# A change to a kernel

A Trainium2 kernel in Tile for eight cores. Each change is traced through the code before it is run; then its result is given, and at the end why.

## The inputs

From the reference program:

~~~python
D_MODEL = 2048
BATCH = 1
SEQ = 256
DEPTH = 1
N_MIXERS = 2
EPS = 1e-6
ML_HEADS = 8
ML_DQK = 128
ML_DV = 256
ML_CHUNK = 64
GATE_CAP = 15.0
SW_HEADS = 32
SW_KV_HEADS = 4
SW_HEAD_DIM = 64
SW_WINDOW = 128
SW_BLOCK = 128
D_FF = 5632
CONV_WIDTH = 3
kernel_name = "hybrid_mlstm_swa_convffn_adaln"
_drawn_inputs = setup_float32
def setup_float32(seed: int = 0) -> dict:
    key = jax.random.key(0)
    ks = jax.random.split(key, 24)
    D, F = D_MODEL, D_FF
    H = ML_HEADS
    ml_in = 2 * H * ML_DQK + 2 * H * ML_DV + 2 * H
    sw_in = (SW_HEADS + 2 * SW_KV_HEADS) * SW_HEAD_DIM
    def nrm(k, shape, scale):
        return jax.random.normal(k, shape, jnp.float32) * scale
    f_bias = jnp.linspace(3.0, 6.0, H, dtype=jnp.float32)
    gate_bias = jnp.concatenate([nrm(ks[4], (H,), 0.1), f_bias + nrm(ks[5], (H,), 0.1)])
    return {
        "x": nrm(ks[0], (BATCH, SEQ, D), 1.0),
        "c": nrm(ks[1], (BATCH, D), 1.0),
        "l0_w_mod": nrm(ks[2], (D, 6 * D), 0.5 * D ** -0.5),
        "l0_b_mod": nrm(ks[3], (6 * D,), 0.01),
        "l0_w_in": nrm(ks[6], (D, ml_in), D ** -0.5),
        "l0_gate_bias": gate_bias,
        "l0_h_norm": 1.0 + nrm(ks[7], (H * ML_DV,), 0.02),
        "l0_w_out": nrm(ks[8], (H * ML_DV, D), (H * ML_DV) ** -0.5),
        "l0_w_up": nrm(ks[9], (D, 2 * F), D ** -0.5),
        "l0_conv_w": nrm(ks[10], (CONV_WIDTH, 2 * F), CONV_WIDTH ** -0.5),
        "l0_conv_b": nrm(ks[11], (2 * F,), 0.01),
        "l0_w_down": nrm(ks[12], (F, D), F ** -0.5),
        "l1_w_mod": nrm(ks[13], (D, 6 * D), 0.5 * D ** -0.5),
        "l1_b_mod": nrm(ks[14], (6 * D,), 0.01),
        "l1_w_qkv": nrm(ks[15], (D, sw_in), D ** -0.5),
        "l1_q_norm": 1.0 + nrm(ks[16], (SW_HEAD_DIM,), 0.02),
        "l1_k_norm": 1.0 + nrm(ks[17], (SW_HEAD_DIM,), 0.02),
        "l1_sinks": nrm(ks[18], (SW_HEADS,), 1.0),
        "l1_w_out": nrm(ks[19], (SW_HEADS * SW_HEAD_DIM, D), (SW_HEADS * SW_HEAD_DIM) ** -0.5),
        "l1_w_up": nrm(ks[20], (D, 2 * F), D ** -0.5),
        "l1_conv_w": nrm(ks[21], (CONV_WIDTH, 2 * F), CONV_WIDTH ** -0.5),
        "l1_conv_b": nrm(ks[22], (2 * F,), 0.01),
        "l1_w_down": nrm(ks[23], (F, D), F ** -0.5),
    }
def setup_float32(seed=0):
    import zlib
    import numpy as np
    out = dict(_drawn_inputs(seed))
    spreads = {}
    factors = {'l0_b_mod': 4.938, 'l0_h_norm': 78.974, 'l0_conv_b': 87.613}
    for name, (base, spread) in spreads.items():
        noise = np.random.default_rng([zlib.crc32(name.encode()), seed]).standard_normal(out[name].shape)
        drawn = base * np.exp(spread * noise) if base else spread * noise
        out[name] = __import__('jax').numpy.asarray(drawn.astype(out[name].dtype))
    for name, factor in factors.items():
        out[name] = (out[name] * factor).astype(out[name].dtype)
    return out
def setup_inputs():
    return {k: jnp.asarray(v).astype(jnp.bfloat16) for k, v in setup_float32(0).items()}
~~~

## The kernel

This version passes the check below.

~~~python
import concourse.bass as bass
import concourse.tile as tile
from concourse import mybir
from concourse.libnrt import PhysicalAddress, get_dma_mask_from_physical, logical_to_physical_core_id
from concourse.masks import make_identity
BF = mybir.dt.bfloat16
F32 = mybir.dt.float32
ACT = mybir.ActivationFunctionType
ALU = mybir.AluOpType
D = 2048
S = 256
NH = 8
DK = 128
DV = 256
FF = 5632
FC = FF // 8
KT = D // 128
EPS = 1e-6
CAP = 15.0
GROUPS = [list(range(8))]
def input_shard_spec():
    return {}
def kernel(tc, ins, outs):
    nc = tc.nc
    with nc.allow_non_contiguous_dma(reason="per-core column slices"), nc.allow_low_precision(
        reason="bf16 operands"
    ):
        _body(tc, nc, ins, outs[0])
def _body(tc, nc, ins, out):
    x_d = ins["x"]
    w_mod = ins["l0_w_mod"]
    w_in = ins["l0_w_in"]
    w_out = ins["l0_w_out"]
    w_up = ins["l0_w_up"]
    w_down = ins["l0_w_down"]
    pe, act, dve, pool, sp = nc.tensor, nc.scalar, nc.vector, nc.gpsimd, nc.sync
    ET = mybir.EngineType
    with (
        tc.sbuf_pool(name="per", bufs=1) as per,
        tc.sbuf_pool(name="wk", bufs=2) as wk,
        tc.sbuf_pool(name="wmp", bufs=3) as wmp,
        tc.psum_pool(name="pm", bufs=5) as pm,
        tc.psum_pool(name="pt", bufs=3) as pt,
        tc.manual_schedule(engines={ET.PE, ET.Activation, ET.DVE, ET.Pool, ET.SP}),
    ):
        def P(shape, dt, name):
            return per.tile(shape, dt, name=name)
        ev0 = P([128, 8, 20], F32, "ev0")
        ev1 = [P([128, 8, 2, 128], BF, f"ev1_{h}") for h in range(2)]
        U = 129
        NU = 2 * U + 2
        ev2 = P([128, 2, 8, NU], BF, "ev2")
        PIECES = [(0, 0, 256), (1, 0, 128), (1, 128, 128)]
        ev3 = [P([128, 8, n], BF, f"ev3_{i}") for i, (_, _, n) in enumerate(PIECES)]
        ev4 = [P([128, 8, 256], BF, f"ev4_{t}") for t in range(2)]
        qkx = P([128, 3, S], BF, "qkx")
        shared = [ev0, qkx, *ev1, ev2, *ev3, *ev4]
        history = []
        last = [4]
        held = []
        def load(dst, src, depth=4):
            depth = last[0] = max(depth, last[0] - 1)
            i = sp.dma_start(out=dst, in_=src)
            while held:
                tc.add_manual_dep(i.ins, held.pop(), mybir.DependencyInfo(
                    mybir.DependencyClass.Sync, mybir.DependencyReason.DATA), reason="let an exchange go first")
            if len(history) >= depth:
                tc.add_manual_dep(i.ins, history[-depth], mybir.DependencyInfo(
                    mybir.DependencyClass.Sync, mybir.DependencyReason.DATA), reason="bounded load queue")
            history.append(i.ins.name)
        c16 = P([16, 128], BF, "c16")
        act.dma_start(out=c16[:], in_=ins["c"][0, :].rearrange("(k p) -> k p", p=128))
        xr = per.tile([128, 2, D], BF, name="xr", tag="big8")
        def load_x(t):
            for h in range(2):
                load(xr[:, t, h * 1024:(h + 1) * 1024], x_d[0, t * 128:(t + 1) * 128, h * 1024:(h + 1) * 1024])
        load_x(0)
        load_x(1)
        pid = nc.partition_id(engines=[ET.SP, ET.Pool, ET.DVE])
        act.preload_act_table_set("natural_log_exp_and_others")
        wmod_v = w_mod.rearrange("(k p) (s n) -> p k s n", p=128, s=6)
        def load_mod_part(w, seg, k, end, step):
            while k < end:
                n = KT - k if KT - k == 4 else step
                load(w[:, k:k + n, :], wmod_v[:, k:k + n, seg, bass.ds(pid * 256, 256)])
                k += n
        def load_mod(seg, step=4, end=KT):
            w = wmp.tile([128, KT, 256], BF, name=f"wm{seg}", tag="wm")
            load_mod_part(w, seg, 0, end, step)
            return w
        wsc1 = load_mod(1)
        wsh1 = load_mod(0)
        idb = P([128, 128], BF, "idb")
        make_identity(nc, idb[:])
        st = P([14, 128], BF, "st")
        pool.dma_start(out=st[0:12, :], in_=ins["l0_b_mod"].rearrange("(s n) -> s n", s=6)[:, bass.ds(pid * 256, 256)]
                       .rearrange("s (j p) -> s j p", p=128))
        pool.dma_start(out=st[12:14, :], in_=ins["l0_h_norm"][bass.ds(pid * 256, 256)].rearrange("(j p) -> j p", p=128))
        gb = P([128, 2], BF, "gb")
        pool.dma_start(out=gb[:], in_=ins["l0_gate_bias"].rearrange("(a h) -> a h", h=8)[:, bass.ds(pid, 1)]
                       .rearrange("a h -> (a h)").partition_broadcast(128))
        win_v = w_in.rearrange("(k p) n -> p k n", p=128)
        mine0 = P([128, 20], F32, "mine0")
        pool.dma_start(out=mine0[:, 4:20].bitcast(BF).rearrange("p (k n) -> p k n", k=2),
                       in_=win_v[:, bass.ds(pid * 2, 2), 6144:6160])
        xs = P([128, 2, 256], BF, "xs")
        for t in range(2):
            pool.tensor_copy(xs[:, t, :], xr[:, t, bass.ds(pid * 256, 256)])
        epst = P([128, 1], F32, "epst")
        dve.memset(epst[:], EPS)
        idf = P([128, 128], F32, "idf")
        make_identity(nc, idf[:])
        maskT = P([128, 128], BF, "maskT")
        dve.memset(maskT[:], 0.0)
        pool.affine_select(out=maskT[:], in_=maskT[:], compare_op=ALU.is_ge, fill=-30000.0,
                           base=0, pattern=[[1, 128]], channel_multiplier=-1)
        tri = P([128, 128], BF, "tri")
        dve.memset(tri[:], 1.0)
        pool.affine_select(out=tri[:], in_=tri[:], compare_op=ALU.is_ge, fill=0.0,
                           base=0, pattern=[[1, 128]], channel_multiplier=-1)
        zer = P([128, 512], BF, "zer")
        dve.memset(zer[:], 0.0)
        win = per.tile([128, KT * 784], BF, name="win", tag="win")
        wqk = win[:, KT * 16:KT * 272].rearrange("p (k n) -> p k n", k=KT)
        wv = win[:, KT * 272:KT * 528].rearrange("p (k n) -> p k n", k=KT)
        wo = win[:, KT * 528:KT * 784].rearrange("p (k n) -> p k n", k=KT)
        qk0 = (pid // 2) * 256 + (pid % 2) * 1024
        def load_qk(k0, k1):
            for k in range(k0, k1, 2):
                load(wqk[:, k:k + 2, :], win_v[:, k:k + 2, bass.ds(qk0, 256)], 7)
        load_qk(0, 10)
        wout = P([128, KT, 256], BF, "wout")
        wu = P([128, 2, KT, 512], BF, "wu")
        wuc = P([128, 2, KT, 256], BF, "wuc")
        wup_v = w_up.rearrange("(k p) (a n) -> p k a n", p=128, a=2)
        def load_up(c, a, chunks):
            for k, n in chunks:
                dst = wu[:, a, k:k + n, c * 256:(c + 1) * 256] if c < 2 else wuc[:, a, k:k + n, :]
                load(dst, wup_v[:, k:k + n, a, bass.ds(pid * FC + min(c * 256, FC - 256), 256)])
        wd = per.tile([128, 6, D], BF, name="wd", tag="win")
        def load_rest():
            for c in range(3):
                for a in range(2):
                    if c or a:
                        load_up(c, a, [(k, 4) for k in range(0, KT, 4)])
            for k in range(5):
                for h in range(2):
                    w = D // 2
                    load(wd[:, k, h * w:(h + 1) * w], w_down[bass.ds(pid * FC + k * 128, 128), h * w:(h + 1) * w])
            for lo in (0, 64):
                load(wd[lo:lo + 64, 5, :], w_down[bass.ds(pid * FC + 640, 64), :])
            return load_mod(5)
        v1 = P([128, 2, 256], BF, "v1")
        aT = P([128, 6, S], BF, "aT")
        onesb = P([128, 1], BF, "onesb")
        onesbb = P([128, 128], BF, "onesbb")
        negf = P([1, 128], BF, "negf")
        with tc.collective(replica_groups=GROUPS, shared_outs=[b[:] for b in shared], sems=14) as cc:
            sems = list(cc.sems)
            def exchange(dst, src, pattern, rearrange=False):
                sem = sems.pop(0)
                kw = dict(rearrange=pattern) if rearrange else dict(repeat=pattern)
                cc.remote_dma_broadcast_einops(dst, src, remote_sem=sem, **kw)
                cc.wait_inc(sem, 16, acquire=[dst])
            def point_to_point(target, dst, src, engines):
                sem = sems.pop(0)
                for arm in tc.SwitchCoreId([ET.Pool], n=512):
                    rank = arm.logical % 8
                    to = logical_to_physical_core_id(arm.logical - rank + target(rank), arm.node_id_4, trn_type="TRN2")
                    mask, n = 0, 0
                    for e in range(16):
                        if n < engines and get_dma_mask_from_physical(arm.pa.phys, to) >> e & 1:
                            mask, n = mask | 1 << e, n + 1
                    assert n == engines
                    pa = PhysicalAddress.from_phys(to, node_id=arm.node_id_4)
                    cc.remote_dma(dst(rank), src(rank), remote_sem=sem, pid=pa.pnc, routing_id=pa.rid, dma_engine_mask=mask)
                return sem
            pc = pt.tile([128, 16], BF, name="pc", tag="t")
            pe.transpose(pc[:], c16[:], idb[0:16, 0:16])
            ce = wk.tile([128, 16], F32, name="ce")
            act.activation(ce[:], pc[:], ACT.Exp, scale=-1.0)
            dve.tensor_scalar(ce[:], ce[:], 1.0, None, ALU.add)
            dve.reciprocal(ce[:], ce[:])
            sc = P([128, 16], BF, "sc")
            scf = P([128, 16], F32, "scf")
            dve.tensor_tensor(scf[:], ce[:], pc[:], ALU.mult)
            dve.tensor_copy(sc[:], scf[:])
            dve.memset(onesb[:], 1.0)
            dve.memset(onesbb[:], 1.0)
            dve.memset(negf[:], -1.0)
            xnT = P([128, KT, S], BF, "xnT")
            def warm(n):
                pw = pt.tile([128, 512], F32, name="pw", tag="t")
                for _ in range(n):
                    pe.matmul(pw[:], idb[:], zer[:], start=True, stop=True)
            def gemv_start(w):
                ps = [pt.tile([128, 1], F32, name="pg", tag="t") for _ in range(2)]
                for g in range(4):
                    gemv_part(ps, w, g)
                return ps
            def gemv_part(ps, w, g):
                for j in range(2):
                    for k in range(4 * g, 4 * g + 4):
                        pe.matmul(ps[j][:], w[:, k, j * 128:(j + 1) * 128], sc[:, k:k + 1], start=k == 0, stop=k == KT - 1)
            def gemv_end(ps, dst, seg):
                for j in range(2):
                    b = cols[:, seg * 2 + j:seg * 2 + j + 1]
                    if j:
                        act.activation(dst[:, j:j + 1], ps[j][:], ACT.Identity, bias=b)
                    else:
                        i = dve.tensor_scalar(dst[:, j:j + 1], ps[j][:], b, None, ALU.add)
                return i.ins.name
            def gemv(w, dst, seg, psum=pt):
                ps = psum.tile([128, 2], F32, name="pg", tag="t" if psum is pt else "m")
                for j in range(2):
                    for k in range(KT):
                        pe.matmul(ps[:, j:j + 1], w[:, k, j * 128:(j + 1) * 128], sc[:, k:k + 1], start=k == 0, stop=k == KT - 1)
                return dve.tensor_tensor(dst, ps[:], cols[:, seg * 2:seg * 2 + 2], ALU.add).ins.name
            def squares(t):
                ss = wk.tile([128, 2], F32, name="ss")
                for h in range(2):
                    junk = xnT[:, 12:16, :].rearrange("p k t -> p (k t)")
                    act.activation(junk, xr[:, t, h * 1024:(h + 1) * 1024], ACT.Square, accum_out=ss[:, h:h + 1])
                return ss
            def root(ss):
                s1 = wk.tile([128, 1], F32, name="s1")
                dve.tensor_tensor(s1[:], ss[:, 0:1], ss[:, 1:2], ALU.add)
                act.activation(s1[:], s1[:], ACT.Ln, scale=1.0 / D, bias=epst[:])
                act.activation(s1[:], s1[:], ACT.Exp, scale=-0.5)
                return s1
            def normalise(t, h, s1):
                dve.tensor_scalar(xr[:, t, h * 512:(h + 1) * 512], xr[:, t, h * 512:(h + 1) * 512], s1[:], None, ALU.mult)
            def trans(t, k):
                px = pt.tile([128, 4, 128], BF, name="px", tag="t")
                for i in range(4):
                    pe.transpose(px[:, i, :], xr[:, t, (k + i) * 128:(k + i + 1) * 128], idb[:])
                return px
            def evac_x(t, g, px, eng=dve):
                dst = xnT[:, 4 * g:4 * g + 4, t * 128:(t + 1) * 128]
                if eng is act:
                    act.activation(dst, px[:], ACT.Copy)
                else:
                    dve.tensor_copy(dst, px[:])
            cols = P([128, 14], F32, "cols")
            pst = pt.tile([128, 14], BF, name="pst", tag="t")
            warm(6)
            pe.transpose(pst[:], st[:], idb[0:14, 0:14])
            s1 = root(squares(0))
            dve.tensor_copy(cols[:], pst[:])
            dve.tensor_scalar(cols[:, 2:4], cols[:, 2:4], 1.0, None, ALU.add)
            dve.tensor_scalar(cols[:, 8:10], cols[:, 8:10], 1.0, None, ALU.add)
            ss1 = squares(1)
            for g in range(4):
                normalise(0, g, s1)
            pxs0 = []
            for g in range(4):
                pxs0.append(trans(0, 4 * g))
                if g == 2:
                    s1 = root(ss1)
                if g > 0:
                    evac_x(0, g - 1, pxs0[g - 1])
            for g in range(4):
                normalise(1, g, s1)
                if g == 0:
                    evac_x(0, 3, pxs0[3])
            pg0 = gemv_start(wsc1)
            pg1 = [pm.tile([128, 1], F32, name="pg", tag="m") for _ in range(2)]
            for g in range(3):
                evac_x(1, g, trans(1, 4 * g), act if g == 1 else dve)
                if g == 0:
                    gemv_end(pg0, mine0[:, 2:4], 1)
                gemv_part(pg1, wsh1, g)
            gemv_part(pg1, wsh1, 3)
            last_mod = gemv_end(pg1, mine0[:, 0:2], 0)
            evac_x(1, 3, trans(1, 12))
            warm(3)
            exchange(ev0[:], mine0[:], "R p f -> S p R f")
            held.append(last_mod)
            load_qk(10, KT)
            for k in range(0, KT, 4):
                load(wv[:, k:k + 4, :], win_v[:, k:k + 4, bass.ds(2048 + pid * 256, 256)])
            for k in range(0, KT, 4):
                load(wo[:, k:k + 4, :], win_v[:, k:k + 4, bass.ds(4096 + pid * 256, 256)])
            wout_v = w_out.rearrange("(k p) n -> p k n", p=128)
            for k, n in ((0, 3), (3, 3), (6, 3), (9, 3), (12, 4)):
                load(wout[:, k:k + n, :], wout_v[:, k:k + n, bass.ds(pid * 256, 256)], 5)
            wmg1 = load_mod(2)
            wsc2 = load_mod(4, 3, 12)
            ccol = P([44, 128], BF, "ccol")
            pool.memset(ccol[:], 0.0)
            for j in range(4):
                src = (ins["l0_conv_w"][j] if j < 3 else ins["l0_conv_b"]).rearrange("(a f) -> a f", a=2)
                r0 = j * 11
                pool.dma_start(out=ccol[r0:r0 + 10, :], in_=src[:, bass.ds(pid * FC, 640)].rearrange("a (t p) -> a t p", p=128))
                pool.dma_start(out=ccol[r0 + 10:r0 + 11, :], in_=src[:, bass.ds(pid * FC + 640, 64)])
            hmT = xnT
            def modulate(eng, dst, src, k):
                r, j = k // 2, k % 2
                if eng is act:
                    act.activation(dst, src, ACT.Identity, scale=ev0[:, r, 2 + j:3 + j], bias=ev0[:, r, j:j + 1])
                else:
                    eng.tensor_scalar(dst, src, ev0[:, r, 2 + j:3 + j], ev0[:, r, j:j + 1], ALU.mult, ALU.add)
            pgt = [pt.tile([128, 16], F32, name=f"pgt{t}", tag="t") for t in range(2)]
            pq = [pm.tile([128, S], F32, name=f"pq{a}", tag="m") for a in range(2)]
            for k in range(KT):
                modulate(act if k % 3 == 2 else dve, hmT[:, k, :], xnT[:, k, :], k)
                for t in range(2):
                    pe.matmul(pgt[t][:], hmT[:, k, t * 128:(t + 1) * 128], ev0[:, k // 2, 4 + k % 2 * 8:12 + k % 2 * 8].bitcast(BF), start=k == 0, stop=k == KT - 1)
                for a in range(2):
                    pe.matmul(pq[a][:], wqk[:, k, a * 128:(a + 1) * 128], hmT[:, k, :], start=k == 0, stop=k == KT - 1)
            gq = P([128, 2, 2], F32, "gq")
            for t in range(2):
                dve.tensor_tensor(gq[:, t, :], pgt[t][:].rearrange("p (a h) -> p a h", a=2)[:, :, bass.ds(pid, 1)]
                                  .rearrange("p a h -> p (a h)"), gb[:], ALU.add)
            act.activation(qkx[:, 0, :], pq[0][:], ACT.Copy, scale=DK ** -0.25)
            dve.tensor_scalar(qkx[:, 2, :], pq[1][:], DK ** -0.25, None, ALU.mult)
            swap = point_to_point(lambda rank: rank ^ 1, lambda rank: qkx[:, 1, :], lambda rank: qkx[:, 2 - 2 * (rank & 1), :], 16)
            cc.wait_inc(swap, 16, acquire=[qkx[:, 1, :]])
            pv = [pm.tile([128, 256], F32, name=f"pv{t}", tag="m") for t in range(2)]
            def v_proj(u0, u1):
                for k in range(2 * u0, 2 * u1):
                    for t in range(2):
                        pe.matmul(pv[t][:], hmT[:, k, t * 128:(t + 1) * 128], wv[:, k, :], start=k == 0, stop=k == KT - 1)
            v_proj(0, 4)
            gf = gq[:].rearrange("p t c -> p (t c)")
            ge = P([128, 4], F32, "ge")
            act.activation(ge[:], gf, ACT.Exp, scale=-2.0 / CAP)
            dve.tensor_scalar(ge[:], ge[:], 1.0, None, ALU.add)
            dve.reciprocal(ge[:], ge[:])
            gc = P([128, 2, 2], F32, "gc")
            dve.tensor_scalar(gc[:].rearrange("p t c -> p (t c)"), ge[:], 2 * CAP, -CAP, ALU.mult, ALU.add)
            ef = P([128, 2], F32, "ef")
            act.activation(ef[:], gc[:, :, 1], ACT.Exp, scale=-1.0)
            nlf = P([128, 2], F32, "nlf")
            act.activation(nlf[:], ef[:], ACT.Ln, bias=1.0)
            pcs = pt.tile([128, 2], F32, name="pcs", tag="t")
            nlp = P([128, 2, 2], BF, "nlp")
            dve.tensor_copy(nlp[:, 0, :], nlf[:])
            dve.tensor_tensor(nlp[:, 1, :], nlf[:], nlp[:, 0, :], ALU.subtract)
            for i in range(2):
                pe.matmul(pcs[:], tri[:], nlp[:, i, :], start=i == 0, stop=False)
            for i in range(2):
                pe.matmul(pcs[:, 1:2], onesbb[:], nlp[:, i, 0:1], start=False, stop=i == 1)
            acol = P([128, 2], F32, "acol")
            dve.tensor_tensor(acol[:], pcs[:], gc[:, :, 0], ALU.add)
            nF = P([128, 2], F32, "nF")
            dve.tensor_copy(nF[:], pcs[:])
            v_proj(4, 6)
            qT = P([128, S], BF, "qT")
            kT = P([128, S], BF, "kT")
            dve.tensor_copy(qT[:], qkx[:, bass.ds(pid % 2, 1), :].rearrange("p a t -> p (a t)"))
            dve.tensor_copy(kT[:], qkx[:, bass.ds(pid % 2 + 1, 1), :].rearrange("p a t -> p (a t)"))
            psc = pm.tile([128, 3, 128], F32, name="psc", tag="m")
            TS = ((0, 0), (1, 0), (1, 1))
            par = pt.tile([1, 256], F32, name="par", tag="t")
            for t in range(2):
                pe.transpose(par[:, t * 128:(t + 1) * 128], acol[:, t:t + 1], idf[:])
            mrow = P([1, 256], BF, "mrow")
            dve.tensor_tensor_scan(out=mrow[:], data0=zer[0:1, 0:256], data1=par[:], initial=0.0, op0=ALU.max, op1=ALU.max)
            v_proj(6, 7)
            for i, (t, s) in enumerate(TS):
                pe.matmul(psc[:, i, :], kT[:, s * 128:(s + 1) * 128], qT[:, t * 128:(t + 1) * 128], start=True, stop=True)
            v_proj(7, 8)
            for t in range(2):
                act.activation(v1[:, t, :], pv[t][:], ACT.Copy)
            dms = {}
            for t, s in TS:
                pdm = pt.tile([128, 128], F32, name="pdm", tag="t")
                if s == t:
                    pe.matmul(pdm[:], idb[:], maskT[:], start=True, stop=False)
                pe.matmul(pdm[:], negf[:], mrow[:, t * 128:(t + 1) * 128], start=s != t, stop=True)
                dm = P([128, 128], F32, f"dm{t}{s}")
                act.activation(dm[:], pdm[:], ACT.Exp, bias=acol[:, s:s + 1])
                dms[t, s] = dm
            po = [pm.tile([128, 2, 128], F32, name="po", tag="m")]
            def o_proj(t, u0, u1):
                for u in range(u0, u1):
                    j, k = u // KT, u % KT
                    pe.matmul(po[t][:, j, :], wo[:, k, j * 128:(j + 1) * 128], hmT[:, k, t * 128:(t + 1) * 128],
                              start=k == 0, stop=k == KT - 1)
            o_proj(0, 0, 8)
            pcl = pt.tile([128, 2, 2], BF, name="pcl", tag="t")
            for t in range(2):
                pe.transpose(pcl[:, t, 0:1], mrow[:, t * 128:(t + 1) * 128], idb[0:1, 0:1])
            ptl = {}
            for i, (t, s) in enumerate(TS):
                w = P([128, 128], BF, f"ptl{t}{s}")
                dve.tensor_tensor(w[:], dms[t, s][:], psc[:, i, :], ALU.mult)
                ptl[t, s] = w
            em = P([128, 2], F32, "em")
            dve.tensor_tensor(em[:], nF[:], pcl[:, :, 0], ALU.subtract)
            act.activation(em[:], em[:], ACT.Exp)
            o_proj(0, 8, 16)
            pn = [pm.tile([128, 256], F32, name=f"pn{t}", tag="m") for t in range(2)]
            pden = pt.tile([128, 2], F32, name="pden", tag="t")
            ssq = P([128, 2], F32, "ssq")
            for t in range(2):
                for s in range(t + 1):
                    pe.matmul(pden[:, t:t + 1], ptl[t, s][:], onesb[:], start=s == 0, stop=s == t)
            for t in range(2):
                for s in range(t + 1):
                    pe.matmul(pn[t][:], ptl[t, s][:], v1[:, s, :], start=s == 0, stop=s == t)
            o_proj(0, 16, 32)
            rd = P([128, 2], F32, "rd")
            dve.scalar_tensor_tensor(rd[:], pden[:], -1.0, em[:], ALU.mult, ALU.max)
            dve.tensor_tensor(rd[:], rd[:], pden[:], ALU.max)
            dve.scalar_tensor_tensor(rd[:], rd[:], EPS, rd[:], ALU.mult, ALU.mult)
            msq = P([128, 2], F32, "msq")
            def head_norm(t):
                jk = wk.tile([128, 256], BF, name="jk")
                act.activation(jk[:], pn[t][:], ACT.Square, accum_out=ssq[:, t:t + 1])
                act.activation(msq[:, t:t + 1], ssq[:, t:t + 1], ACT.Ln, scale=1.0 / DV, bias=rd[:, t:t + 1])
                act.activation(msq[:, t:t + 1], msq[:, t:t + 1], ACT.Exp, scale=-0.5)
                og = wk.tile([128, 256], BF, name="og")
                dve.tensor_scalar(og[:], pn[t][:], msq[:, t:t + 1], None, ALU.mult)
                return og
            last_turn = []
            def turn(og):
                pog = pt.tile([128, 2, 128], BF, name="pog", tag="t")
                for j in range(2):
                    pe.transpose(pog[:, j, :], og[:, j * 128:(j + 1) * 128], idb[:])
                w = wk.tile([128, 2, 128], BF, name="ogT")
                for j in range(2):
                    i = dve.tensor_scalar(w[:, j, :], pog[:, j, :], cols[:, 12 + j:13 + j], None, ALU.mult)
                last_turn.append(i.ins.name)
                return w
            def gate(t):
                eo = wk.tile([128, 2, 128], F32, name="eo")
                act.activation(eo[:], po[t][:], ACT.Exp, scale=-1.0)
                act.activation(eo[:], eo[:], ACT.Ln, bias=1.0)
                sg = wk.tile([128, 2, 128], BF, name="sgo")
                act.activation(sg[:], eo[:], ACT.Exp, scale=-1.0)
                return sg
            def send_o(t, ogT, sg):
                o1 = P([128, 2, 128], BF, f"o1_{t}")
                i = dve.tensor_tensor(o1[:], ogT[:], sg[:], ALU.mult)
                exchange(ev1[t][:], o1[:], "R p j f -> S p R j f")
                return i.ins.name
            xsT = P([128, 2, S], BF, "xsT")
            pxs = pt.tile([128, 2, S], BF, name="pxs", tag="t")
            for j in range(2):
                for t in range(2):
                    pe.transpose(pxs[:, j, t * 128:(t + 1) * 128], xs[:, t, j * 128:(j + 1) * 128], idb[:])
            po.append(pm.tile([128, 2, 128], F32, name="po", tag="m"))
            og0 = head_norm(0)
            sg0 = gate(0)
            o_proj(1, 0, 6)
            ogT0 = turn(og0)
            send_o(0, ogT0, sg0)
            held.append(last_turn[0])
            load_mod_part(wsc2, 4, 12, KT, 4)
            dve.tensor_copy(xsT[:], pxs[:])
            og1 = head_norm(1)
            g1 = P([128, 2], F32, "g1")
            sc2 = P([128, 2], F32, "sc2")
            o_proj(1, 6, 32)
            gemv(wmg1, g1[:], 2)
            ogT1 = turn(og1)
            sg1 = gate(1)
            held.append(send_o(1, ogT1, sg1))
            wsh2 = load_mod(3, 4, 8)
            ccols = P([128, 44], F32, "ccols")
            pcc = pt.tile([128, 44], BF, name="pcc", tag="t")
            pe.transpose(pcc[:], ccol[:], idb[0:44, 0:44])
            dve.tensor_copy(ccols[:], pcc[:])
            wsum = P([128, 11], F32, "wsum")
            dve.tensor_tensor(wsum[:], ccols[:, 0:11], ccols[:, 11:22], ALU.add)
            dve.tensor_tensor(wsum[:], wsum[:], ccols[:, 22:33], ALU.add)
            warm(1)
            def cw(tap, ft):
                return ccols[:, tap * 11 + ft:tap * 11 + ft + 1]
            x1T = [P([128, 2, 128], F32, f"x1T{t}") for t in range(2)]
            hf = [P([128, NU], BF, f"hf{t}") for t in range(2)]
            dve.memset(hf[0][:, 0:2 * U].rearrange("p (j n) -> p j n", j=2)[:, :, 128], 0.0)
            x1 = [P([128, 256], F32, f"x1_{t}") for t in range(2)]
            py = []
            def w_out_proj(t, j, k0=0, k1=KT):
                if j == 0 and k0 == 0:
                    py.append([pm.tile([128, 128], F32, name="py", tag="m") for _ in range(2)])
                for k in range(k0, k1):
                    pe.matmul(py[t][j][:], wout[:, k, j * 128:(j + 1) * 128], ev1[t][:, k // 2, k % 2, :],
                              start=k == 0, stop=k == KT - 1)
            def residual_sum(t):
                sq = wk.tile([128, 2, 128], BF, name="sq")
                prs = pt.tile([128, 1], F32, name="prs", tag="t")
                for j in range(2):
                    dve.scalar_tensor_tensor(x1T[t][:, j, :], py[t][j][:], g1[:, j:j + 1],
                                             xsT[:, j, t * 128:(t + 1) * 128], ALU.mult, ALU.add)
                    act.activation(sq[:, j, :], x1T[t][:, j, :], ACT.Square)
                sqs[t] = (sq, prs)
            sqs = {}
            def scale_hf(t):
                dve.tensor_scalar(hf[t][:, 0:128], x1T[t][:, 0, :], sc2[:, 0:1], None, ALU.mult)
                act.activation(hf[t][:, U:U + 128], x1T[t][:, 1, :], ACT.Copy, scale=sc2[:, 1:2])
            def squares_sum(t):
                sq, prs = sqs[t]
                for j in range(2):
                    pe.matmul(prs[:], sq[:, j, :], onesb[:], start=j == 0, stop=j == 1)
                return dve.tensor_copy(hf[t][:, 2 * U:2 * U + 2].bitcast(F32), prs[:]).ins.name
            def send_hf(t, after):
                held.append(after)
                exchange(ev2[:, t].bitcast(F32), hf[t][:].bitcast(F32), "R p f -> S p R f")
            def residual(t):
                pxx = pt.tile([128, 256], F32, name="pxx", tag="t")
                for j in range(2):
                    pe.transpose(pxx[:, j * 128:(j + 1) * 128], x1T[t][:, j, :], idf[:])
                act.activation(x1[t][:], pxx[:], ACT.Copy)
            rb = P([128, S], F32, "rb")
            def rstd():
                tot = wk.tile([128, 2], F32, name="tot")
                dve.reduce_sum(tot[:], ev2[:, :, :, 2 * U:2 * U + 2].bitcast(F32), axis=mybir.AxisListType.XY)
                act.activation(tot[:], tot[:], ACT.Ln, scale=1.0 / D, bias=epst[:])
                act.activation(tot[:], tot[:], ACT.Exp, scale=-0.5)
                dg = wk.tile([128, 2, S], BF, name="dg", bufs=1)
                for t in range(2):
                    c = slice(t * 128, (t + 1) * 128)
                    dve.tensor_scalar(dg[:, 0, c], idf[:], tot[:, t:t + 1], None, ALU.mult)
                    dve.scalar_tensor_tensor(dg[:, 1, c], idf[:], tot[:, t:t + 1], dg[:, 0, c], ALU.mult, ALU.subtract)
                return dg
            def spread(dg):
                prb = pt.tile([128, S], F32, name="prb", tag="t")
                for i in range(2):
                    pe.matmul(prb[:], onesbb[:], dg[:, i, :], start=i == 0, stop=i == 1)
                act.activation(rb[:], prb[:], ACT.Copy)
            w_out_proj(0, 0)
            w_out_proj(0, 1)
            residual_sum(0)
            gemv(wsc2, sc2[:], 4)
            scale_hf(0)
            send_hf(0, squares_sum(0))
            load_mod_part(wsh2, 3, 8, KT, 4)
            load_up(0, 0, [(0, 4), (4, 4), (8, 4)])
            w_out_proj(1, 0)
            w_out_proj(1, 1)
            residual_sum(1)
            scale_hf(1)
            residual(0)
            squares_sum(1)
            residual(1)
            warm(4)
            send_hf(1, gemv_end(gemv_start(wsh2), hf[1][:, 0:258].rearrange("p (j n) -> p j n", j=2)[:, :, 128], 3))
            load_up(0, 0, [(12, 4)])
            wmg2 = load_rest()
            wux = P([128, KT, 2, 64], BF, "wux")
            zz = [P([128, 2 + S], BF, f"zz{ft}") for ft in range(11)]
            bs = P([128, 11], F32, "bs")
            pus = {}
            gates = {}
            acs = {}
            def weights(ft, k):
                if ft == 10:
                    return wux[:, k].rearrange("p a n -> p (a n)")
                a, i = ft // 5, ft % 5
                return wu[:, a, k, i * 128:(i + 1) * 128] if i < 4 else wuc[:, a, k, 64:192]
            def mm_up(ft, k):
                pe.matmul(pus[ft][:], weights(ft, k), ev2[:, :, k // 2, (k % 2) * U:(k % 2) * U + U],
                          start=k == 0, stop=k == KT - 1)
            def mm_up_half(ft, t, k):
                pe.matmul(halves[ft][t][:], weights(ft, k), ev2[:, t, k // 2, (k % 2) * U:(k % 2) * U + U],
                          start=k == 0, stop=k == KT - 1)
            def new_up(ft, pool=pm):
                pus[ft] = pool.tile([128, 2, U], F32, name="pu", tag="m" if pool is pm else "t")
            halves = {}
            def evac(ft):
                z = zz[ft]
                if ft in halves:
                    for t in range(2):
                        dve.tensor_tensor(z[:, 2 + t * 128:130 + t * 128], halves[ft][t][:, 0:128],
                                          rb[:, t * 128:(t + 1) * 128], ALU.mult)
                    sh = halves[ft][1][:, 128:129]
                else:
                    dve.tensor_tensor(z[:, 2:258].rearrange("p (t n) -> p t n", t=2), pus[ft][:, :, 0:128],
                                      rb[:].rearrange("p (t n) -> p t n", t=2), ALU.mult)
                    sh = pus[ft][:, 1, 128:129]
                ac = wk.tile([128, S], F32, name="ac", bufs=4)
                acs[ft] = ac
                act.activation(bs[:, ft:ft + 1], sh, ACT.Identity, scale=wsum[:, ft:ft + 1], bias=cw(3, ft))
                act.activation(z[:, 0:2], sh.to_broadcast([128, 2]), ACT.Copy, scale=-1.0)
                act.activation(ac[:], z[:, 2:258], ACT.Identity, scale=cw(2, ft), bias=bs[:, ft:ft + 1])
            def tap(ft, i):
                z, ac = zz[ft], acs[ft]
                dve.scalar_tensor_tensor(ac[:], z[:, i:i + S], cw(i, ft), ac[:], ALU.mult, ALU.add)
            def gate_of(ft):
                r = slice(64, 128) if ft == 10 else slice(0, 128)
                sg = P([128, S], BF, f"sg{ft}")
                act.activation(sg[r, :], acs[ft][0:r.stop - r.start, :], ACT.Silu)
                gates[ft] = sg
            def product(ft):
                ac = acs[ft]
                if ft < 10:
                    dve.tensor_tensor(aT[:, ft - 5, :], gates[ft - 5][:], ac[:], ALU.mult)
                else:
                    for lo in (0, 64):
                        dve.tensor_tensor(aT[lo:lo + 64, 5, :], gates[10][64:128, :], ac[64:128, :], ALU.mult)
            convs = []
            products = []
            def finish_conv(between=lambda: None):
                ft = convs.pop(0) if convs else None
                if ft is not None:
                    tap(ft, 1)
                between()
                if ft is not None:
                    tap(ft, 0)
                    if ft < 5 or ft == 10:
                        gate_of(ft)
                while products:
                    product(products.pop(0))
                if ft is not None and ft >= 5:
                    products.append(ft)
            g2 = P([128, 2], F32, "g2")
            g2p = P([128, 2, 2], BF, "g2p")
            g2b = P([128, 256], F32, "g2b")
            def g2_gemv():
                gemv(wmg2, g2[:], 5, pm)
                dve.tensor_copy(g2p[:, 0, :], g2[:])
                dve.tensor_tensor(g2p[:, 1, :], g2[:], g2p[:, 0, :], ALU.subtract)
            def g2_spread():
                pgb = pm.tile([128, 256], F32, name="pgb", tag="m")
                for j in range(2):
                    for i in range(2):
                        pe.matmul(pgb[:, j * 128:(j + 1) * 128], g2p[:, i, j:j + 1].to_broadcast([128, 128]), idb[:],
                                  start=i == 0, stop=i == 1)
                dve.tensor_copy(g2b[:], pgb[:])
            def extra(eng, a, k0, k1):
                for k in range(k0, k1, 4):
                    eng.tensor_copy(wux[:, k:k + 4, a], wuc[:, a, k:k + 4, 192:256])
            for ft in (0, 1):
                halves[ft] = [pm.tile([128, U], F32, name="pu", tag="m") for _ in range(2)]
            for t, k0, k1 in ((0, 0, 12), (1, 0, 12), (0, 12, 16), (1, 12, 16)):
                if (t, k0) == (0, 12):
                    dg = rstd()
                    act.preload_act_table_set("silu_and_others")
                for k in range(k0, k1):
                    for ft in (0, 1):
                        mm_up_half(ft, t, k)
            for ft in (5, 6):
                new_up(ft, pt)
            for k in range(KT):
                for ft in (5, 6):
                    mm_up(ft, k)
                if k == 1:
                    spread(dg)
            for ft in (0, 1):
                evac(ft)
                convs.append(ft)
            finish_conv()
            finish_conv()
            for ft in (5, 6):
                evac(ft)
                convs.append(ft)
            finish_conv()
            for ft in (2, 3, 7, 8, 4, 9, 10):
                if ft == 4:
                    extra(pool, 0, 0, 16)
                if ft == 9:
                    extra(dve, 1, 0, 16)
                new_up(ft)
                for k in range(KT):
                    mm_up(ft, k)
                finish_conv(lambda: evac(ft))
                convs.append(ft)
            while convs or products:
                finish_conv()
            part_ = per.tile([128, 2 * D], BF, name="part", tag="big8")
            part, o = [], 0
            for _, _, n in PIECES:
                part.append(part_[:, o:o + 8 * n].rearrange("p (s c) -> p s c", s=8))
                o += 8 * n
            def down_bank(t, b, ks, pd, slots=slice(0, 8)):
                for k in ks:
                    r = slice(0, 128) if k < 5 else slice(64 * (b % 2), 64 * (b % 2) + 64)
                    rhs = wd[r, k, :].rearrange("p (s c) -> p s c", s=8)[:, slots, b * 64:(b + 1) * 64]
                    pe.matmul(pd[:].rearrange("p (s c) -> p s c", c=64)[:, slots, :],
                              aT[r, k, t * 128:(t + 1) * 128], rhs,
                              start=k == (5 if t else 0), stop=k == (4 if t else 5))
            def down_out(t, b, pd, eng, slots=slice(0, 8)):
                i = 0 if t == 0 else 1 + b // 2
                dst = part[i][:, slots, b * 64 - PIECES[i][1]:b * 64 - PIECES[i][1] + 64]
                src = pd[:].rearrange("p (s c) -> p s c", c=64)[:, slots, :]
                if eng is act:
                    act.activation(dst, src, ACT.Copy)
                else:
                    dve.tensor_copy(dst, src)
            def send_part(i):
                exchange(ev3[i][:], part[i], "R p S f -> S p R f", rearrange=True)
            def final_sum(i):
                n = PIECES[i][2]
                if i < 2:
                    f = wk.tile([128, n], F32, name="f0", bufs=1)
                    dve.reduce_sum(f[:], ev3[i][:].rearrange("p r f -> p f r"), axis=mybir.AxisListType.X)
                else:
                    f = pt.tile([128, n], F32, name="pf", tag="t")
                    for r in range(8):
                        pe.matmul(f[:], idb[:], ev3[i][:, r, :], start=r == 0, stop=r == 7)
                return f
            fin = [P([128, 256], BF, f"fin{t}") for t in range(2)]
            def final_part(i, f):
                t, c, n = PIECES[i]
                f1 = wk.tile([128, 256], F32, name="f1")
                dve.tensor_tensor(f1[:, 0:n], f[:], g2b[:, c:c + n], ALU.mult)
                return dve.tensor_tensor(fin[t][:, c:c + n], f1[:, 0:n], x1[t][:, c:c + n], ALU.add).ins.name
            banks = [pm.tile([128, 512], F32, name="pd", tag="m") for _ in range(5)]
            banks += [pt.tile([128, 512], F32, name="pd", tag="t") for _ in range(3)]
            for k in range(5):
                for b in range(4):
                    down_bank(0, b, [k], banks[b])
            for t in range(2):
                for b in range(4):
                    down_bank(t, b, [5], banks[4 * t + b])
            for b in range(4):
                down_out(0, b, banks[b], act if b % 2 else dve)
            send_part(0)
            def store(t, r0, r1):
                return sp.dma_start(out=out[0, t * 128 + r0:t * 128 + r1, :], in_=ev4[t][r0:r1].rearrange("p r f -> p (r f)"))
            g2_gemv()
            for b in range(4):
                down_bank(1, b, range(5), banks[4 + b])
                down_out(1, b, banks[4 + b], act)
                if b == 0:
                    g2_spread()
                if b == 1:
                    send_part(1)
                    final_part(0, final_sum(0))
                if b == 2:
                    exchange(ev4[0][:], fin[0][:], "R p f -> S p R f")
                if b == 3:
                    send_part(2)
            with tc.If(pid == 0):
                store(0, 0, 64)
            final_part(1, final_sum(1))
            arrivals = []
            def send_out(c, n):
                sem = point_to_point(lambda rank: 0, lambda rank: ev4[1][:, rank, c:c + n],
                                     lambda rank: fin[1][:, c:c + n], 8)
                arrivals.append((sem, ev4[1][:, :, c:c + n]))
            send_out(0, 128)
            done = final_part(2, final_sum(2))
            send_out(128, 128)
            with tc.If(pid == 0):
                tc.add_manual_dep(store(0, 64, 128).ins, done, mybir.DependencyInfo(
                    mybir.DependencyClass.Sync, mybir.DependencyReason.DATA), reason="let the last exchange go first")
                for sem, dst in arrivals:
                    cc.wait_inc(sem, 64, acquire=[dst])
                store(1, 0, 128)
~~~

## The check

Each version is built for the chip and then run in the instruction-level simulator with its race detector on. The run must end, and the outputs must be finite and agree with the reference within bounds. A version can fail by a data race, a semaphore race, a deadlock, NaN or inf, wrong values, a read of memory that it has not written, or a refusal by the build. The simulator fills memory that was never written with NaN and refuses most reads of bytes that still belong to an earlier tile. Tile gives a tile its slot at its first write; tiles of one tag take their slots in the order in which the code first writes them, while other ready work may be reordered; a deadlock over slots is found when the kernel is built. The race detector takes semaphore waits and drains, with what follows from them, as order. Queue order serves between TensorE's matmuls and transposes, except in the row-tile case below; on another engine it does not order a compute instruction's write after an earlier compute instruction's read, whatever the distance. It also counts as data races, when nothing orders them, two engines on one PSUM bank and 32-partition quadrant, reads included; two matmuls from different row tiles of one tiling mode into one bank and quadrant; and two Pool instructions in which different Q7 cores both read or both write the same 16 partitions, the cores being counted from each operand's start partition. A wait on an engine's compute instruction covers its earlier compute instructions. Most reads of SBUF or PSUM bytes last written under another tensor's name are refused, padding included.

## Change 1, to the kernel above

~~~diff
--- before.py
+++ after.py
@@ -143,12 +143,13 @@
                 for a in range(2):
                     if c or a:
                         load_up(c, a, [(k, 4) for k in range(0, KT, 4)])
-            for k in range(5):
+            for k in (0, 1, 2, 3, 5, 4):
                 for h in range(2):
                     w = D // 2
-                    load(wd[:, k, h * w:(h + 1) * w], w_down[bass.ds(pid * FC + k * 128, 128), h * w:(h + 1) * w])
-            for lo in (0, 64):
-                load(wd[lo:lo + 64, 5, :], w_down[bass.ds(pid * FC + 640, 64), :])
+                    if k < 5:
+                        load(wd[:, k, h * w:(h + 1) * w], w_down[bass.ds(pid * FC + k * 128, 128), h * w:(h + 1) * w])
+                    else:
+                        load(wd[64 * h:64 * h + 64, 5, 0:w], w_down[bass.ds(pid * FC + 640, 64), h * w:(h + 1) * w])
             return load_mod(5)
         v1 = P([128, 2, 256], BF, "v1")
         aT = P([128, 6, S], BF, "aT")
@@ -620,7 +621,7 @@
                     for i in range(2):
                         pe.matmul(pgb[:, j * 128:(j + 1) * 128], g2p[:, i, j:j + 1].to_broadcast([128, 128]), idb[:],
                                   start=i == 0, stop=i == 1)
-                dve.tensor_copy(g2b[:], pgb[:])
+                act.activation(g2b[:], pgb[:], ACT.Copy)
             def extra(eng, a, k0, k1):
                 for k in range(k0, k1, 4):
                     eng.tensor_copy(wux[:, k:k + 4, a], wuc[:, a, k:k + 4, 192:256])
@@ -666,13 +667,16 @@
             for _, _, n in PIECES:
                 part.append(part_[:, o:o + 8 * n].rearrange("p (s c) -> p s c", s=8))
                 o += 8 * n
-            def down_bank(t, b, ks, pd, slots=slice(0, 8)):
-                for k in ks:
-                    r = slice(0, 128) if k < 5 else slice(64 * (b % 2), 64 * (b % 2) + 64)
-                    rhs = wd[r, k, :].rearrange("p (s c) -> p s c", s=8)[:, slots, b * 64:(b + 1) * 64]
-                    pe.matmul(pd[:].rearrange("p (s c) -> p s c", c=64)[:, slots, :],
-                              aT[r, k, t * 128:(t + 1) * 128], rhs,
-                              start=k == (5 if t else 0), stop=k == (4 if t else 5))
+            def down_mm(t, b, k, pd, slots=slice(0, 8), rows=slice(0, 128), start=False, stop=False):
+                n = 8 if k < 5 else 4
+                rhs = wd[rows, k, 0:n * 256].rearrange("p (s c) -> p s c", s=n)[:, :, b * 64:(b + 1) * 64]
+                pe.matmul(pd[:].rearrange("p (s c) -> p s c", c=64)[:, slots, :],
+                          aT[rows, k, t * 128:(t + 1) * 128], rhs, start=start, stop=stop)
+            def down_short(t, banks, i):
+                for b in range(4):
+                    h = (b + i) % 2
+                    down_mm(t, b, 5, banks[b], slice(4 * h, 4 * h + 4), slice(64 * h, 64 * h + 64),
+                            start=t == 1 and i == 0, stop=t == 0 and i == 1)
             def down_out(t, b, pd, eng, slots=slice(0, 8)):
                 i = 0 if t == 0 else 1 + b // 2
                 dst = part[i][:, slots, b * 64 - PIECES[i][1]:b * 64 - PIECES[i][1] + 64]
@@ -701,23 +705,28 @@
                 return dve.tensor_tensor(fin[t][:, c:c + n], f1[:, 0:n], x1[t][:, c:c + n], ALU.add).ins.name
             banks = [pm.tile([128, 512], F32, name="pd", tag="m") for _ in range(5)]
             banks += [pt.tile([128, 512], F32, name="pd", tag="t") for _ in range(3)]
-            for k in range(5):
-                for b in range(4):
-                    down_bank(0, b, [k], banks[b])
-            for t in range(2):
-                for b in range(4):
-                    down_bank(t, b, [5], banks[4 * t + b])
+            short = 0
+            for k in (0, 1, 2, 3, 5, 4, 5):
+                if k == 5:
+                    for t in range(2):
+                        down_short(t, banks[4 * t:], short)
+                    short += 1
+                else:
+                    for b in range(4):
+                        down_mm(0, b, k, banks[b], start=k == 0)
             for b in range(4):
                 down_out(0, b, banks[b], act if b % 2 else dve)
             send_part(0)
             def store(t, r0, r1):
                 return sp.dma_start(out=out[0, t * 128 + r0:t * 128 + r1, :], in_=ev4[t][r0:r1].rearrange("p r f -> p (r f)"))
-            g2_gemv()
             for b in range(4):
-                down_bank(1, b, range(5), banks[4 + b])
+                for k in range(5):
+                    down_mm(1, b, k, banks[4 + b], stop=k == 4)
+                    if (b, k) == (1, 3):
+                        g2_spread()
                 down_out(1, b, banks[4 + b], act)
                 if b == 0:
-                    g2_spread()
+                    g2_gemv()
                 if b == 1:
                     send_part(1)
                     final_part(0, final_sum(0))
~~~

### Trace

1. Hunks in order.
- `load_rest`: the row blocks of `wd` load in order 0,1,2,3,5,4. Block 5 now holds half the columns per half of the partitions, in `wd[64h:64h+64, 5, 0:1024]`.
- `g2_spread`: the PSUM read of `pgb` into `g2b` moves from DVE to ACT.
- `down_bank` becomes `down_mm` and `down_short`. The K=64 matmuls now write 4 slots (256 columns) of a bank, and each bank gets two, from two row halves.
- Main part: the k order is (0,1,2,3,5,4,5), with start/stop redistributed. `g2_gemv` moves after bank 4 is copied out, and `g2_spread` moves into b=1 after k=3. Pool tags `m` and `t` are involved. No semaphore is touched.

2. Loads. Before, there were 10 loads for k=0..4 plus 2 for block 5, 12 in all. Now it is six k times two h, again 12, so `history` and `depth` see the same count. For h=0 the destination is `wd[0:64,5,0:1024]` from columns 0:1024 of rows pid*704+640..+703. For h=1 it is `wd[64:128,5,0:1024]` from columns 1024:2048. Both sides are 64 by 1024. `w` is set inside the h loop before both branches. `wd[:,5,1024:2048]` is now never written. Does anything read it? `down_mm` with k=5 has n=4 and takes `wd[rows, k, 0:n * 256]`, that is 0:1024. The unwritten half stays unread.

3. Shapes and indices of a short matmul. Take t=0, i=0, b=1: h=1, slots 4:8, rows 64:128. The rhs is `wd[64:128,5,0:1024]` viewed as 4 by 256, columns 64:128 of each, giving [64,4,64]. The output slots 4..7 of the bank are 256 contiguous fp32. Slot s means output columns s*256+b*64..; with h=1, local slot 0 is global column 1024, which is slot 4. That matches the load. lhsT is `aT[64:128,5,0:128]`, and `product(10)` writes the same 64 channels at both `lo` 0 and 64, so either half serves. For i=1, h=0: slots 0:4, rows 0:64, columns 0:1024. Together each bank gets all eight slots once. The values are right, and both operands start on the same partition, 0 or 64.

4. Written bits, t=0. Bank b gets start at k=0 over 512 columns, then k=1,2,3 add, short 0 adds to half, k=4 adds to all, short 1 adds to the other half with stop. Half of the columns never see a stop. Does that matter? The Trainium skill's PSUM page says the last-matmul flag behaves like no flag on hardware, so on hardware the read finds a complete sum. The first matmul covered the whole bank.

5. Written bits, t=1. Bank 4 (b=0), i=0: h=0, slots 0:4, `start=t == 1 and i == 0` is true. This clears the bits of the whole 2 KiB bank and overwrites columns 0:256. i=1: h=1, slots 4:8, start false; the bits there were cleared, so columns 256:512 are overwritten. Then k=0..4 of `down_mm(1, ...)` have start false and add to all 512 columns, with stop at k=4. Were start also true at i=1, columns 0:256 would lose their bits, but it is not. Each product enters exactly once, and nothing stale enters.

6. Row tiles. Queue order does not serve between different row tiles of one tiling mode into one bank and quadrant. Do two such writes meet? In one `down_short` call the b loop puts rows 0:64 in banks 0 and 2, rows 64:128 in banks 1 and 3; t=1 does the same in banks 4 to 7. No bank is hit twice in one pass. Across passes, bank 0 is written from rows 0:64 in pass 0 and rows 64:128 in pass 1, and bank 4 likewise. This is the suspicion of a race.

7. What lies between the passes? The list (…,5,4,5) puts four `down_mm(0, b, 4, banks[b])` between, each with rows 0:128. A full-height matmul occupies both row halves and is not a row tile of the K=64 mode, so queue order holds from the pass 0 matmul to it and from it to the pass 1 matmul. For banks 0 to 3 the full matmul even writes the same bank. For banks 4 to 7 the order follows through the full matmuls into other banks: pass 0, then k=4, then pass 1. The tensor engine page says matmuls start and complete in program order. That chain depends on the order of PE instructions, which the code gives and `manual_schedule` names PE among its engines. Whether the detector follows the chain through another bank is the one thing the printed lines do not show outright, but by the stated rule order is transitive.

8. The next neighbours: after pass 1 come full matmuls to bank 4 with k=0, again full height after half height. Bank 5 follows the same way, so no second half-height write comes after pass 1.

9. Operands before first read. PE now asks for `aT[:,5]` before `aT[:,4]`. `products` empties ft 9 before ft 10, both on DVE ahead of any `down_out`, and no product waits for a down matmul. PE stalls only. The load of block 5 also precedes block 4; neither load depends on PE beyond `wd` taking the slot of `win`, whose last reader, `o_proj`, is much earlier.

10. Slots. Tag `m` has five: pd0..pd4. First writes come as pd0..3 at k=0, then pd4 in pass 0, whose t=1 branch also writes pd5..7 in tag `t`. After that, `pg` and `pgb` each need a freed slot of tag `m`, such as that of pd0, freed by `down_out(0,0)` on DVE, or that of pd1, freed by `down_out(0,1)` on ACT. Both copies precede the loop and wait only on PE matmuls already issued. No slot cycle arises. The `pf` tile in tag `t` follows pd5's release by the copy at b=1, before `final_sum(2)`.

11. The moved gate vector. `g2_gemv` at the end of b=0 gives `g2` and `g2p` on DVE; `g2_spread` at (1,3) reads `g2p`, so the definition precedes the use. PE waits there for DVE, whose earlier work is only the t=0 copies and the products. `g2b` is then written by ACT, before ACT's `down_out(1,1)`. `final_part(0)` reads it at the end of b=1, after the write in the code, and Tile's tracking gives DVE a wait on ACT. ACT reading PSUM and writing fp32 SBUF is legal; Copy already runs around it.

12. Bank conflicts around the spread. `pgb` matmuls fall between k=3 and k=4 of bank 5. Its own bank is a different slot, so its start flag clears nothing of bank 5, and ACT's read of it shares no bank with PE's open group. The `pg` read on DVE is alike: its slot holds no other live tile. Each is a whole bank.

13. Weighing. Layout, flags, slots and waits agree. The riskiest new access is pass 1 writing banks 4 to 7 from the opposite row half, with no semaphore; it is closed by `for k in (0, 1, 2, 3, 5, 4, 5)`, whose full-height k=4 matmuls separate the passes. If anything fails, it should be a data race there. The forecast is a pass.

Verdict before the run: it passes the check (chance of passing: 82 in 100).

### Result

The version failed with a data race.

~~~text
concourse.bass_interp.WorkerRaceCondition: Worker process crashed during simulation: 1 (exit code 1), 2 (exit code 1), 3 (exit code 1), 4 (exit code 1), 5 (exit code 1), 6 (exit code 1), 7 (exit code 1), 8 (exit code 1)
Worker 1 raised bass_rust.PsumBankConflict: PSUM bank conflict (core 0): PE WRITE(pd_1872) and the earlier PE WRITE(pd_1872) both use PSUM bank 0, partitions 0-31, and nothing orders them: the earlier instruction is PE instruction #1390 and engine PE is only synchronized with PE instructions through #1356. PSUM collision: two Tensor Engine matmuls from different row tiles (stationary operands at SBUF partitions 0 and 64, tiling mode 64x128) write the same PSUM bank quadrant (partitions 0-127 and 0-127) without ordering. The PE array runs different row tiles of one tiling mode concurrently; on  [cut]
Prior Instruction I-1896 :  PE Matmult wait:S[DMAHW7_88]>=160 out=[dt.float32@pd_1872_set:[[512, 128], [1, 256]]] in=[dt.bfloat16@wd_185_set+10240:[[12288, 64], [256, 4], [1, 64]], dt.bfloat16@aT_187_set+1280:[[1536, 64], [1, 128]]] start_tensor_calc=False stop_tensor_calc=False tile_size=(64, 128) tile_position=(0, 0) ldweights=False  layer=timed_kernel
Current Instruction I-1908 :  PE Matmult out=[dt.float32@pd_1872_set+256:[[512, 128], [1, 256]]] in=[dt.bfloat16@wd_185_set+796672:[[12288, 64], [256, 4], [1, 64]], dt.bfloat16@aT_187_set+99584:[[1536, 64], [1, 128]]] start_tensor_calc=False stop_tensor_calc=True tile_size=(64, 128) tile_position=(64, 0) ldweights=False  update:S[PE_88]+=29 layer=timed_kernel
Prior Instruction Traceback:
File "kernel.py", line 28, in kernel
_body(tc, nc, ins, outs[0])
File "kernel.py", line 712, in _body
down_short(t, banks[4 * t:], short)
File "kernel.py", line 678, in down_short
down_mm(t, b, 5, banks[b], slice(4 * h,
~~~

## Trying a fix

The message names two matmuls into `pd_1872`, on bank 0: I-1896 reads `wd` at +10240 (partition 0) into columns 0:256, and I-1908 at +796672 = 64*12288+10240 (partition 64) into 256:512. They are `down_short` passes 0 and 1 for t=0, b=0, twelve matmuls apart. Step 6 suspected this; step 7 wrongly let the full-height k=4 matmuls order them. PE was synchronized only through #1356, while the earlier write is #1390. `h = (b + i) % 2` sets it off, sending both row tiles to every one of the eight banks. A repair can be a wait, an explicit drain or one row tile per bank. Splitting `wd` block 5 by 128-column groups lets bank b take all slots from half b//2, so one pass suffices without a stall. The message's explanation is cut after "on".

~~~diff
--- before.py
+++ after.py
@@ -150,5 +150,6 @@
                         load(wd[:, k, h * w:(h + 1) * w], w_down[bass.ds(pid * FC + k * 128, 128), h * w:(h + 1) * w])
                     else:
-                        load(wd[64 * h:64 * h + 64, 5, 0:w], w_down[bass.ds(pid * FC + 640, 64), h * w:(h + 1) * w])
+                        load(wd[64 * h:64 * h + 64, 5, 0:w].rearrange("p (s c) -> p s c", s=8),
+                             w_down.rearrange("n (s a c) -> n s a c", s=8, a=2)[bass.ds(pid * FC + 640, 64), :, h, :])
             return load_mod(5)
         v1 = P([128, 2, 256], BF, "v1")
@@ -668,14 +669,13 @@
                 part.append(part_[:, o:o + 8 * n].rearrange("p (s c) -> p s c", s=8))
                 o += 8 * n
-            def down_mm(t, b, k, pd, slots=slice(0, 8), rows=slice(0, 128), start=False, stop=False):
-                n = 8 if k < 5 else 4
-                rhs = wd[rows, k, 0:n * 256].rearrange("p (s c) -> p s c", s=n)[:, :, b * 64:(b + 1) * 64]
-                pe.matmul(pd[:].rearrange("p (s c) -> p s c", c=64)[:, slots, :],
+            def down_mm(t, b, k, pd, rows=slice(0, 128), start=False, stop=False):
+                n, c = (D, b * 64) if k < 5 else (D // 2, b % 2 * 64)
+                rhs = wd[rows, k, 0:n].rearrange("p (s c) -> p s c", s=8)[:, :, c:c + 64]
+                pe.matmul(pd[:].rearrange("p (s c) -> p s c", c=64),
                           aT[rows, k, t * 128:(t + 1) * 128], rhs, start=start, stop=stop)
-            def down_short(t, banks, i):
-                for b in range(4):
-                    h = (b + i) % 2
-                    down_mm(t, b, 5, banks[b], slice(4 * h, 4 * h + 4), slice(64 * h, 64 * h + 64),
-                            start=t == 1 and i == 0, stop=t == 0 and i == 1)
+            def down_short(t, banks):
+                for b in (0, 2, 1, 3):
+                    h = b // 2
+                    down_mm(t, b, 5, banks[b], slice(64 * h, 64 * h + 64), start=t == 1)
             def down_out(t, b, pd, eng, slots=slice(0, 8)):
                 i = 0 if t == 0 else 1 + b // 2
@@ -706,13 +706,11 @@
             banks = [pm.tile([128, 512], F32, name="pd", tag="m") for _ in range(5)]
             banks += [pt.tile([128, 512], F32, name="pd", tag="t") for _ in range(3)]
-            short = 0
-            for k in (0, 1, 2, 3, 5, 4, 5):
+            for k in (0, 1, 2, 3, 5, 4):
                 if k == 5:
                     for t in range(2):
-                        down_short(t, banks[4 * t:], short)
-                    short += 1
+                        down_short(t, banks[4 * t:])
                 else:
                     for b in range(4):
-                        down_mm(0, b, k, banks[b], start=k == 0)
+                        down_mm(0, b, k, banks[b], start=k == 0, stop=k == 4)
             for b in range(4):
                 down_out(0, b, banks[b], act if b % 2 else dve)
~~~

Each bank now receives one short matmul from one row half, so no bank and quadrant sees two row tiles. Bank b takes columns s*256+b*64, found in half b//2 at s*128+(b%2)*64. The two loads still make twelve in all and still fill 1024 columns, in runs of 128. The risks are the strided source view and the order 0, 2, 1, 3, in which tag `t` gets its slots; a fault hidden in the moved gate vector seems less probable. Chance of passing: 86 in 100.

The patched version passed the check.

The pass bears out that opposite row halves in one bank were the fault; the patched version was not run on a chip. The patch cures it: each bank takes its short product from one half, with all eight slots and no added wait. It gives up the second short pass after k=4 and the unbroken 1024-column source rows of the block 5 loads. The moved gate vector was not tested alone.

## Why change 1 failed

The deciding rule stands in the check: queue order serves between TensorE's matmuls and transposes, except across row tiles of one tiling mode in one bank and quadrant. Full-height matmuls between two such writes do not restore it for the detector; a wait on the earlier write, or a drain, would.

The passing kernel had the same half-height form, but `64 * (b % 2)` gave each bank one row half only.

The Trainium skill's PSUM page reports measured collisions between writes from different row tiles into one bank and quadrant.

The trace in hindsight. Step 7 went wrong, after step 6 had named the right suspicion. It said a full-height matmul "is not a row tile of the K=64 mode, so queue order holds" on both sides and joined the two by transitivity. That assumed queue order is an edge the detector chains. The check exempts row tiles and counts semaphore waits and drains as order, and no printed line between the passes adds a wait on pass 0. In-order start and completion, cited from the tensor engine page, does not by itself show that two writes never overlap.

Step 7 also admitted that the printed lines do not show whether the detector follows the chain through another bank, yet step 13 called the matter closed. Step 13 took banks 4 to 7 as the riskiest; the message names a t=0 bank, for which step 7 had the extra comfort that k=4 writes the same bank. The patched version leaves no such pair to order, so it needs no answer to step 7's question.

To carry over. When a change sends matmuls from different row tiles of one tiling mode into the same PSUM bank and quadrant, look for a semaphore wait or a drain between them; intervening full-height matmuls on the PE queue are not taken as order by this check.
